# A change to a kernel

A Trainium2 kernel in raw Bass. Each change is traced through the code before it is run; then its result is given, and at the end why.

## The inputs

From the reference program:

~~~python
D_MODEL = 1024
BATCH = 1
SEQ = 512
DEPTH = 2
MEM_LEN = 256
N_BRANCH = 4
CHUNK = 64
EPS = 1e-6
MLSTM_HEADS = 4
MLSTM_HD = D_MODEL // (N_BRANCH * MLSTM_HEADS)
MLSTM_W = MLSTM_HEADS * MLSTM_HD
CONV_WIDTH = 4
GLA_HEADS = 4
GLA_DK = D_MODEL // (2 * N_BRANCH * GLA_HEADS)
GLA_DV = D_MODEL // (N_BRANCH * GLA_HEADS)
GLA_QK_W = GLA_HEADS * GLA_DK
GLA_V_W = GLA_HEADS * GLA_DV
GLA_RANK = 16
GLA_TAU = 16.0
S5_GROUP = 16
S5_GROUPS = D_MODEL // (N_BRANCH * S5_GROUP)
S5_W = S5_GROUPS * S5_GROUP
S5_STATE = 64
S5_DT_MIN = 0.001
S5_DT_MAX = 0.1
HGRN_HEADS = 4
HGRN_DK = D_MODEL // (N_BRANCH * HGRN_HEADS)
HGRN_W = HGRN_HEADS * HGRN_DK
XATTN_HEADS = 4
XATTN_HD = D_MODEL // XATTN_HEADS
MLP_HIDDEN = 4 * D_MODEL
MIX_SPLIT_WIDTHS = (
    MLSTM_W, MLSTM_W, MLSTM_W, MLSTM_HEADS, MLSTM_HEADS, MLSTM_W,
    GLA_QK_W, GLA_QK_W, GLA_V_W, GLA_RANK, GLA_V_W,
    S5_W,
    HGRN_W, HGRN_W, HGRN_W, HGRN_W,
    N_BRANCH * D_MODEL,
)
~~~

The reference program's inputs, by name, type and shape:

~~~text
x: float32 [1, 512, 1024]
mem: float32 [1, 256, 1024]
norm_mix: float32 [2, 1024]
w_in: float32 [2, 1024, 7192]
mlstm_conv_w: float32 [2, 4, 512]
mlstm_conv_b: float32 [2, 512]
mlstm_i_bias: float32 [2, 4]
mlstm_f_bias: float32 [2, 4]
mlstm_norm: float32 [2, 256]
gla_w_a2: float32 [2, 16, 128]
gla_b_a: float32 [2, 128]
gla_norm: float32 [2, 256]
s5_lam_re: float32 [2, 16, 64]
s5_lam_im: float32 [2, 16, 64]
s5_b_re: float32 [2, 16, 64, 16]
s5_b_im: float32 [2, 16, 64, 16]
s5_c_re: float32 [2, 16, 16, 64]
s5_c_im: float32 [2, 16, 16, 64]
s5_d: float32 [2, 16, 16]
s5_log_step: float32 [2, 16]
s5_w_glu: float32 [2, 256, 512]
s5_b_glu: float32 [2, 512]
hgrn_lb_logits: float32 [2, 256]
hgrn_norm: float32 [2, 256]
w_branch: float32 [2, 4, 256, 1024]
w_out: float32 [2, 1024, 1024]
norm_xattn: float32 [2, 1024]
norm_mem: float32 [2, 1024]
xattn_w_q: float32 [2, 1024, 1024]
xattn_w_kv: float32 [2, 1024, 2048]
xattn_w_o: float32 [2, 1024, 1024]
norm_mlp: float32 [2, 1024]
mlp_w1: float32 [2, 1024, 4096]
mlp_w2: float32 [2, 4096, 1024]
norm_final: float32 [1024]
~~~

## The kernel

This version passes the check below. Parts that the changes do not touch are left out, as marked.

~~~python
from contextlib import ExitStack
import numpy as np
import concourse.bass as bass
from concourse import mybir
F32 = mybir.dt.float32
F32R = mybir.dt.float32r
I32 = mybir.dt.int32
ALU = mybir.AluOpType
ACT = mybir.ActivationFunctionType
P = 128
D = 1024
KC = D // P
SEQ = 512
DEPTH = 2
MEM = 256
CH = 64
NCH = SEQ // CH
TT = SEQ // P
EPS = 1e-6
HD = 64
GDK = 32
RANK = 16
S5_T = 4
S5_N = SEQ // S5_T
S5_TILES = 8
HIDDEN = 4 * D
BW = 256
# ... lines 28 to 30 left out
PI = float(np.pi)
COL = {}
# ... lines 33 to 39 left out
PROW = {}
_at = 0
for _name, _n in (("norm_mix", 8), ("norm_xattn", 8), ("norm_mem", 8), ("norm_mlp", 8), ("mlstm_conv_w", 16),
                  ("mlstm_conv_b", 4), ("mlstm_norm", 2), ("gla_norm", 2), ("hgrn_norm", 2), ("s5_d", 2),
                  ("gla_b_a", 1), ("s5_b_glu", 4), ("lb0", 2), ("lb1", 2), ("s5_lam_re", 8), ("s5_lam_im", 8),
                  ("norm_final", 8), ("if_bias", 1), ("step", 8), ("hg_c0", 2), ("hg_c1", 2)):
    PROW[_name] = _at
    _at += _n
NROW = _at
# ... lines 49 to 55 stand in the diff
LEVELS = [0, 32, 16, 8, 4, 2, 1]
def shape_constants():
    c = np.zeros((P, NCONST), np.float32)
    def put(name, a):
        at, n = CCOL[name]
        c[:a.shape[0], at:at + n] = a
    r = np.arange(P)
    put("ident", np.eye(P, dtype=np.float32))
    put("head_mean", (r[:, None] // HD == r[None, :] // HD).astype(np.float32) / HD)
    put("mean", np.full((P, P), 1.0 / D, np.float32))
    put("ones", np.ones((P, 64), np.float32))
    t = np.arange(CH)
    put("neg", np.where(r[:, None] % CH <= t[None, :], 0.0, NEG).astype(np.float32))
    put("reset", np.broadcast_to((np.arange(SEQ) % CH != 0).astype(np.float32), (P, SEQ)))
    pair = np.zeros((4, 2, P), np.float32)
    head = np.zeros((4, 4, 64), np.float32)
# ... lines 72 to 74 left out
    both = np.zeros((P, 2, 256), np.float32)
# ... lines 76 to 78 left out
    put("pair_sel", both.reshape(P, 512))
    four = np.zeros((4, 32, 256), np.float32)
    four[:, 0:4] = head.reshape(4, 256)
    put("head_sel", four.reshape(P, 256))
    put("parity", np.stack([(r // 16) % 2 == 0, (r // 16) % 2 == 1], 1).astype(np.float32))
    pick = np.zeros((P, 36), np.float32)
    for g in range(4):
        for h in range(4):
# ... lines 87 to 92 stand in the diff
    for n, w in enumerate(LEVELS):
        if w == 0:
            m[:, n] = s == tt
        else:
            m[:, n] = (s // (2 * w) == tt // (2 * w)) & (s % (2 * w) < w) & (tt % (2 * w) >= w)
    return c, m.reshape(P, -1)
def block_order():
    order = [(n, "full") for n in ("r_i", "g_v", "r_f", "r_q", "g_qk", "g_r", "r_g", "gate3_0", "m_q", "m_k", "m_v", "m_o",
                                   "branch3_0", "gate3_1", "branch3_1", "gate3_2", "branch3_2", "gate3_3", "branch3_3", "s_u")]
    order += [(f"{what}1_{c}", "full") for c in range(4) for what in ("gate", "branch")]
# ... lines 103 to 116 left out
UNIT, UNITS = {}, []
# ... lines 118 to 127 left out
def is_last(u):
    name, part = UNITS[u]
    return part == units_of(name) - 1
ALL_UNITS = DEPTH * NUNIT
# ... lines 132 to 134 left out
PER_LAYER = dict(
# ... lines 136 to 140 left out
    hg_gate_in=4, hg_kq_ready=1, s5_sin_in=2, th_ready=38, values_ready=10, gl_kq_ready=2, gl_gate_in=3, narrow_in=32, narrow_vector=2, narrow_tensor=3,
    hg_exp=8, hg_kt_ready=2, mlstm_cin_ready=4, s5_sin_ready=1, head_squares=6, head_factors=12, y_hi=8, gl_exp=8,
    mlstm_mth_ready=4, mlstm_a1=2, gl_kt_ready=1, s5_u_ready=2, mlstm_stack_ready=5, mlstm_rows_split=4, mlstm_rows_out=5,
    mlstm_mex_ready=1, mlstm_mbd_ready=1, s5_xp_zero=2, s5_ct_ready=2, s5_bt_ready=4, s5_sq=2, s5_tanh=2,
# ... lines 145 to 151 stand in the diff
    attn_mx_ready=4, attn_p_ready=16, attn_osplit_ready=8, up_squared=32, up_ready=32, unscaled_hi=8,
    unscaled_ready=8)
def build(nc, ins, out):
    (x, mem, norm_mix, w_in, mlstm_conv_w, mlstm_conv_b, mlstm_i_bias, mlstm_f_bias, mlstm_norm, gla_w_a2, gla_b_a,
# ... lines 156 to 158 left out
    mem_scratch = nc.dram_tensor("mem_scratch", (P, KC * MEM), F32, kind="Internal").ap()
    ctx = ExitStack()
    with ctx:
        def sb(name, shape, dt=F32):
            return ctx.enter_context(nc.sbuf_tensor(name, shape, dt))
        X = sb("x_t", [P, KC, SEQ])
        Hhi = sb("h_hi", [P, KC, SEQ], F32R)
        Hlo = sb("h_lo", [P, KC, SEQ], F32R)
        merged_at = nc.sbuf_base
        MG = sb("merged", [P, KC, SEQ])
        MG_R = nc.alloc_sbuf_tensor_at("merged_split", [P, KC, SEQ], F32R, offset=merged_at)
# ... lines 170 to 174 left out
        YR = sb("work", [P, 8 + 33, 512])
# ... lines 176 to 178 left out
        KTlo = nc.alloc_sbuf_tensor_at("keys_lo", [P, KC, MEM], F32R, offset=phases_at)
        GROWS = nc.alloc_sbuf_tensor_at("gate_rows", [P, 2048], F32R, offset=phases_at)
        AROWS, BROWS = GROWS[:, 0:512], GROWS[:, 512:768]
        head_sel = GROWS[:, 768:1280].rearrange("p (h a m) -> p h a m", h=4, a=2)
        pair_sel = GROWS[:, 1280:1792].rearrange("p (n j m) -> p n j m", n=2, j=2)
        TH = sb("gate_t", [P, 2, SEQ])
        CO = sb("consts_sb", [P, NCONST])
        LM = sb("masks_sb", [P, len(LEVELS), CH], I32)
        PTA = sb("params_all", [P, DEPTH, NROW])
# ... lines 188 to 191 left out
        R = lambda a, n=1: YR[:, 8 + a:8 + a + n, :]
        flat = lambda ap: ap.rearrange("p a b -> p (a b)")
        LP = R(25)[0:36, 0, :]
        NW = R(31)[:, 0, 0:192].rearrange("p (k c) -> p k c", k=KC)
        NWS = R(31)[:, 0, 256:512].rearrange("p (k c) -> p k c", k=KC)
        NT = R(30)[:, 0, :]
        Rf = lambda a, n: flat(R(a, n))
        def const(name):
            at, n = CCOL[name]
            return CO[:, at:at + n]
        ident, head_mean, mean_w = const("ident"), const("head_mean"), const("mean")
        ones64, neg_mask, reset = const("ones"), const("neg"), const("reset")
        parity = const("parity")
        now = [0]
        col = lambda name, n=0, ahead=0: PTA[:, now[0] + ahead, PROW[name] + n:PROW[name] + n + 1]
        colr = lambda name, n, parts: PTA[parts, now[0], PROW[name] + n:PROW[name] + n + 1]
        def of_layer(s, count):
            return s, count + now[0] * PER_LAYER[s.name]
        def psum_set(name):
            n = now[0] * NBLOCK + BLOCK[name]
            return n % 2, n // 2
# ... lines 213 to 219 stand in the diff
            shape[axis] = n
            return a.to_broadcast(shape)
        def sem(name):
            return ctx.enter_context(nc.semaphore(name))
# ... lines 224 to 239 left out
        nw_in, narrow_v, narrow_pe = sem("narrow_in"), sem("narrow_vector"), sem("narrow_tensor")
        y_act, y_hi, y_ready = sem("y_act"), sem("y_hi"), sem("y_ready")
        mg_ready, mghi_ready, mgs_ready = sem("mg_ready"), sem("mghi_ready"), sem("mg_split_ready")
        x_ready = sem("x_ready")
        values_ready = sem("values_ready")
        VALUES_AT = {"hg": 4, "gl": 8, "mlstm": 10}
        class Mixer:
            def __init__(self, pre, tiles, dk, q, k, v, g, gr, e, xx, att, kt, state, o, sq, gscale, oscale, norm):
                self.pre, self.J, self.dk, self.gscale, self.oscale, self.norm = pre, tiles, dk, gscale, oscale, norm
                self.W = tiles * SEQ
                self.Q, self.K, self.Gc = Rf(q, tiles), Rf(k, tiles), Rf(g, tiles)
                self.V = Rf(v, 2).rearrange("p (t c) -> p t c", t=TT)
                self.GR = R(gr, 2)
                self.E = [Rf(e + tiles * i, tiles) for i in range(2)]
                self.X = [Rf(xx + tiles * i, tiles) for i in range(2)]
                self.att = Rf(att, 2)
                self.KT = Rf(kt, tiles).rearrange("p (t c) -> p t c", t=TT)
                self.per = P // dk
                self.S = Rf(state, 2)[:, :tiles * 7 * HD].rearrange("p (j c v) -> p j c v", j=tiles, c=7)
# ... lines 259 to 261 left out
                self.d_ready, self.e_ready, self.x_ready = sem(pre + "_diff"), sem(pre + "_exp"), sem(pre + "_x")
                self.lev_done, self.picked = sem(pre + "_scores"), sem(pre + "_picked")
                self.within, self.kd_ready = sem(pre + "_within_chunks"), sem(pre + "_kdecay_ready")
                self.kt_done, self.kt_ready = sem(pre + "_kt_done"), sem(pre + "_kt_ready")
                self.kv_done, self.s_ready = sem(pre + "_kv_done"), sem(pre + "_state_ready")
                self.o_done = sem(pre + "_o_done")
            def score_bank(self, level, h):
# ... lines 269 to 278 stand in the diff
        MONES = R(4)[:, 0, 64:128]
        WORK = YR[:, :, :].rearrange("p a b -> p (a b)")
        def ones_and_values(rows, t, h):
            one, v = 512 * (8 + 4) + 64, 512 * (8 + 5) + t * BW + HD * h
            return WORK[rows, one:2 * v - one].rearrange("p (a s) -> p a s", a=2)[:, :, 0:64]
        MQK = [R(a)[:, 0, :] for a in (9, 0, 1, 2)]
        MTHG = [R(16 + j)[:, 0, :] for j in range(4)]
        MBD = Rf(14, 4).rearrange("p (h t s) -> p h t s", h=4, t=TT)
        MATT = Rf(18, 2).rearrange("p (b c) -> p b c", b=2)
        MKT = Rf(20, 2).rearrange("p (t j b v) -> p t j b v", t=TT, j=2, b=2)
        MS = [Rf(a, 2)[:, 0:7 * 128].rearrange("p (c v) -> p c v", c=7) for a in (22, 28)]
# ... lines 290 to 292 left out
        MAW = Rf(32, 1)[:, 0:256].rearrange("p (t c) -> p t c", t=TT)
# ... lines 294 to 298 left out
        XP = Rf(0, 4).rearrange("p (r t u c) -> p r u t c", r=2, u=S5_T, t=8)
        CL = Rf(0, 4).rearrange("p (r j t c) -> p r j t c", r=2, j=S5_T, t=8)
        BT = Rf(8, 4).rearrange("p (t r s) -> p t r s", t=8, r=2)
        U4 = YR[:, 5:7, :].rearrange("p a b -> p (a b)").rearrange("p (t n) -> p t n", t=8)
        KST = Rf(16, 2).rearrange("p (j t c) -> p j t c", j=S5_T, t=8)
        SW = [Rf(20 + 2 * n, 2).rearrange("p (t n) -> p t n", t=8) for n in range(2)]
        TB = [PHASES[:, 1024 * n:1024 * n + 1024].rearrange("p (t n) -> p t n", t=8) for n in range(2)]
        SZ = [Rf(4, 2), Rf(6, 2)]
        ST = [Rf(12, 2), Rf(14, 2), Rf(18, 2)]
        SX = [Rf(28 + 2 * n, 2).rearrange("p (t n) -> p t n", t=8) for n in range(2)]
        UU = R(26, 2)
        T4 = [Rf(20, 2), Rf(28, 2)]
        GATE_AHEAD = {(2, 1): R(10, 2), (2, 2): R(12, 2), (0, 1): R(30, 2)}
        WGLU = Rf(8, 2).rearrange("p (k c) -> p k c", k=2)
# ... lines 313 to 317 left out
        s_names = ("prm", "sin_in", "sin_ready", "xp_zero", "xp_ready", "cp_ready", "ct_done", "ct_ready", "bt_done", "bt_ready", "kk_done", "kk_ready",
                   "cl_ready", "u_ready", "w_done", "u4_in", "x_ready", "y_done", "wglu_in", "ys_ready", "sq", "poly", "tanh",
# ... lines 320 to 323 left out
        MBASE = Rf(28, 4).rearrange("p (k m) -> p k m", k=KC)
        MMhi = YS_R[:, 28:32, :].rearrange("p a b -> p (a b)").rearrange("p (k m) -> p k m", k=KC)
        MMlo = YS_R[:, 32:36, :].rearrange("p a b -> p (a b)").rearrange("p (k m) -> p k m", k=KC)
        MMX = Rf(16, 4).rearrange("p (k m) -> p k m", k=KC)
        KThi = YS_R[:, 36:40, :].rearrange("p a b -> p (a b)").rearrange("p (k m) -> p k m", k=KC)
# ... lines 329 to 331 left out
        PB = [Rf(0, 2).rearrange("p (t m) -> p t m", t=TT), Rf(2, 2).rearrange("p (t m) -> p t m", t=TT)]
# ... lines 333 to 345 left out
        FB = [G[(DEPTH * NBLOCK - 2) % 2], G[(DEPTH * NBLOCK - 1) % 2], M[0:2], M[2:4]]
# ... lines 347 to 352 left out
        block = ctx.enter_context(nc.Block())
        def chained(eng, chain):
            count = {}
            def do(ins, s=None):
                s = chain if s is None else s
                count[s.name] = count.get(s.name, 0) + 1
                ins.then_inc(s, 1)
                eng.wait_ge(s, count[s.name])
# ... lines 361 to 371 left out
        def _(sp):
            sp.dma_start(CO[:, 0:P], consts[:, 0:P]).then_inc(p_x[0], 16)
            for t in range(TT):
                sp.dma_start(R(2 * t, 2).rearrange("p a b -> p (a b)"), x[0, t * P:(t + 1) * P, :]).then_inc(p_x[t], 16)
                if t == 0:
                    sp.wait_ge(p_vec, 1)
                    sp.dma_start(Rf(24, 1)[0:KC, 0:P], norm_mix[0].rearrange("(a b) -> a b", b=P)).then_inc(p_x[0], 16)
            def param_rows(l, landed):
                stage = Rf(24 + l, 1)[:, 0:P]
                for name, src in (("norm_mix", norm_mix), ("norm_xattn", norm_xattn), ("norm_mem", norm_mem),
# ... lines 382 to 384 left out
                    n = src.shape[1] // P
                    sp.dma_start(stage[PROW[name]:PROW[name] + n, :],
                                 src[l].rearrange("(a b) -> a b", b=P)).then_inc(landed, 16)
                    yield
                sp.dma_start(stage[PROW["mlstm_conv_w"]:PROW["mlstm_conv_w"] + 16, :],
                             mlstm_conv_w[l].rearrange("k (a b) -> (k a) b", b=P)).then_inc(landed, 16)
                yield
                sp.dma_start(stage[PROW["s5_d"]:PROW["s5_d"] + 2, :],
                             s5_d[l].rearrange("(a g) h -> a (g h)", a=2)).then_inc(landed, 16)
                yield
                for name, src in (("s5_lam_re", s5_lam_re), ("s5_lam_im", s5_lam_im)):
                    sp.dma_start(stage[PROW[name]:PROW[name] + 8, :],
                                 src[l].rearrange("(t a) q -> t (a q)", a=2)).then_inc(landed, 16)
                    yield
                for m in range(2):
                    sp.dma_start(stage[PROW[f"lb{m}"]:PROW[f"lb{m}"] + 2, :],
                                 hgrn_lb_logits[m].rearrange("(a b) -> a b", b=P)).then_inc(landed, 16)
                    yield
                sp.dma_start(stage[PROW["norm_final"]:PROW["norm_final"] + 8, :],
                             norm_final.rearrange("(a b) -> a b", b=P)).then_inc(landed, 16)
                yield
                r = PROW["if_bias"]
# ... lines 407 to 410 left out
                for a in range(2):
                    src = s5_log_step[l].rearrange("(t a) -> a t", a=2)[a:a + 1, :]
                    sp.dma_start(SM[64 * a:64 * a + 64, 16 + 8 * l:24 + 8 * l],
                                 src.to_broadcast([64, 8]), allow_slow_non_contiguous=True).then_inc(landed, 16)
                    yield
            for L in range(DEPTH):
                now[0] = L
                for unit, (name, part) in enumerate(UNITS):
                    u = L * NUNIT + unit
                    row = part * 2 * P
                    def rows(src, c, r0=0):
                        return src[r0 + row:r0 + row + 2 * P, c:c + BW]
                    if name.startswith("branch"):
                        b, c = int(name[6]), int(name[8])
                        src = w_branch[L][b, :, c * BW:(c + 1) * BW]
                    elif name == "g_qk":
                        src = rows(w_in[L], COL["g_q"])
                    elif name in COL:
                        src = rows(w_in[L], COL[name])
                    elif name.startswith("gate"):
                        src = rows(w_in[L], COL["gates"] + int(name[4]) * D + int(name[6]) * BW)
                    elif name.startswith("out"):
                        src = rows(w_out[L], int(name[3]) * BW)
                    elif name.startswith("kv"):
                        src = rows(xattn_w_kv[L], int(name[2]) * BW)
                    elif name.startswith("q"):
                        src = rows(xattn_w_q[L], int(name[1]) * BW)
                    elif name.startswith("o"):
                        src = rows(xattn_w_o[L], int(name[1]) * BW)
                    elif name.startswith("up"):
                        src = rows(mlp_w1[L], (4 * int(name[2]) + int(name[4])) * BW)
                    else:
                        src = rows(mlp_w2[L], int(name[6]) * BW, int(name[4]) * D)
                    if u >= RING:
# ... lines 445 to 452 stand in the diff
                    if u == 4:
                        sp.dma_start(CO[:, P:], consts[:, P:]).then_inc(p_dma, 16)
                    if u == 8:
                        sp.dma_start(R(20, 4).rearrange("p (t a) b -> p t (a b)", t=2),
                                     mem[0].rearrange("(t p) d -> p t d", p=P)).then_inc(p_rows, 16)
                        sp.dma_start(LM[:, :, :], level_masks.rearrange("p (l c) -> p l c", c=CH)).then_inc(p_rows, 16)
# ... lines 459 to 479 left out
                    if (name, part) in U4_AFTER:
                        i4 = U4_AFTER.index((name, part))
                        if i4 == 0:
# ... lines 483 to 485 left out
                        for uu in range(S5_T):
                            j = S5_T - 1 - uu
                            src = UU[32 * i4:32 * i4 + 32, :, :].rearrange("p f (j n) -> p f j n", j=S5_T)[:, :, j, :]
                            sp.dma_start(U4[32 * uu:32 * uu + 32, i4::4, :], src).then_inc(ss["u4_in"], 16)
# ... lines 490 to 492 left out
                    if (name, part) == ("branch2_3", 0):
                        sp.wait_ge(p_out, 16)
                        sp.wait_ge(*of_layer(at["base_free"], 1))
                        sp.dma_start(Rf(28, 4), mem_scratch).then_inc(at["mem_base_in"], 16)
# ... lines 497 to 510 left out
        def _(pe):
            def mm(o, w, a, start=True, stop=True):
                return pe.matmul(o, w, a, start=start, stop=stop, skip_group_check=True)
            def parts(name, hi, lo, kind="fm", n=SEQ, ready=None, ready_at=0):
# ... lines 515 to 518 left out
                for un in range(units):
# ... lines 520 to 523 left out
                    for reg in range(nt):
                        for k in range(kcs):
# ... lines 526 to 538 left out
                            else:
                                per = 2 if nt == 4 else 1
                                o = G[s][reg // per][:, (reg % per) * BW:(reg % per) * BW + BW]
                                tok = slice(reg * P, reg * P + P)
# ... lines 543 to 546 left out
                            for q, (a, b) in enumerate(ops):
                                i = mm(o, a, b, start=start and q == 0, stop=last and q == 2)
# ... lines 549 to 561 left out
            def norm(n):
                pe.wait_ge(*of_layer(sq_used, 7 * n + 7))
                mm(M[3][:, :], mean_w, NS).then_inc(ms_done, 1)
            def norm_tokens(n, bank):
                pe.wait_ge(*of_layer(sq_used, 7 * n + 7))
# ... lines 567 to 572 stand in the diff
                    if m.J == 2:
                        pe.wait_ge(*of_layer(m.g_ready, 5))
                    else:
                        pe.wait_ge(*of_layer(head_rs, 4))
                else:
                    pe.wait_ge(*of_layer(m.x_ready, l))
# ... lines 579 to 585 stand in the diff
                    rows = slice(m.dk * (h % m.per), m.dk * (h % m.per) + m.dk)
                    base = (h // m.per) * SEQ
                    for c in range(NCH):
                        at_ = m.score_cols(h) + (c // 2) * CH
                        tok = slice(base + c * CH, base + c * CH + CH)
                        late = qq[rows, tok]
                        if l:
                            late = late.rearrange("p (n a c) -> p n a c", a=2, c=LEVELS[l])[:, :, 1, :]
                        i = mm(m.score_bank(l, h)[64 * (c % 2):64 * (c % 2) + 64, at_:at_ + n], kk[rows, tok], late)
# ... lines 595 to 607 stand in the diff
                    for c in range(NCH):
                        p0 = 64 * (c % 2)
                        at_ = (h // m.per) * 256 + (c // 2) * HD
                        i = mm(M[2 + c % 2][r0:r0 + m.dk, at_:at_ + HD], m.KT[p0:p0 + 64, c // 2, m.dk * h:m.dk * h + m.dk],
                               m.V[p0:p0 + 64, c // 2, HD * h:HD * h + HD])
                i.then_inc(m.kv_done, 1)
            def outputs(m):
                pe.wait_ge(*of_layer(m.s_ready, 2))
                for j in range(2):
                    for t in range(TT):
                        for a in range(2):
# ... lines 619 to 625 stand in the diff
                    pe.wait_ge(*of_layer(m.within, j + 1))
                    for c in range(1, NCH):
                        for h in (2 * j, 2 * j + 1):
                            rows = slice(64 * (h % 2), 64 * (h % 2) + 64)
                            jt, r0 = h // m.per, m.dk * (h % m.per)
                            at_ = (c // 2) * CH
                            i = mm(M[2 * (c % 2) + j][rows, at_:at_ + CH], m.S[r0:r0 + m.dk, jt, c - 1, :],
                                   m.Q[r0:r0 + m.dk, jt * SEQ + c * CH:jt * SEQ + (c + 1) * CH], start=False, stop=True)
                    i.then_inc(m.o_done, 1)
            def head_norm(n, sq):
                for j in range(2):
                    pe.wait_ge(*of_layer(head_sq, 2 * n + j + 1))
                    mm(M[2 + j][:, :], head_mean, sq[:, j, :]).then_inc(head_ms, 1)
# ... lines 639 to 649 left out
            def x_columns(t, ks, bank):
                for k in ks:
                    i = pe.transpose(bank(k)[:, t * P:(t + 1) * P], Rf(2 * t + k // 4, 1)[:, (k % 4) * P:(k % 4 + 1) * P], ident)
                return i
            def params(l):
                pe.wait_ge(p_x[1] if l else p_rows, 16 * 22 if l else 16 * 23)
                pe.transpose(M[l][:, 0:P], Rf(24 + l, 1)[:, 0:P], ident).then_inc(p_pe, 1)
            def mem_columns():
                pe.wait_ge(p_vec, 9)
                for n in range(4):
                    for k in range(2):
                        for t in range(2):
                            kc = 2 * n + k
                            i = pe.transpose(M[n][:, k * 256 + t * P:k * 256 + (t + 1) * P],
                                             Rf(20 + 2 * t + kc // 4, 1)[:, (kc % 4) * P:(kc % 4 + 1) * P], ident)
# ... lines 665 to 668 left out
            pe.transpose(G[0][0][:, 0:P], Rf(24, 1)[:, 0:P], ident).then_inc(p_pe, 1)
# ... lines 670 to 677 left out
            for L in range(DEPTH):
# ... lines 679 to 704 left out
                pe.wait_ge(*of_layer(narrow_v, 1))
                for k in range(KC):
                    g = k % 4
                    i = mm(M[3][32 * g:32 * g + 32, :], NWS[:, k, :], X[:, k, :], start=k < 4, stop=k >= 4)
# ... lines 709 to 712 left out
                pe.wait_ge(*of_layer(narrow_v, 2))
                mm(M[3][0:36, :], const("if_sel"), NT).then_inc(narrow_pe, 1)
                pe.wait_ge(*of_layer(params_in, 16 * 8))
                mm(M[2][:, :], WA2[:, :], NT).then_inc(narrow_pe, 1)
# ... lines 717 to 782 left out
                for j in range(2):
                    mm(M[1 + j][:, :], pair_sel[:, 0, j, :], AROWS).then_inc(ms["ib_done"], 1)
                    if j:
                        pe.wait_ge(*of_layer(ms["rows_out"], 1))
                    mm(M[3 if j == 0 else 0][:, :], pair_sel[:, 1, j, :], AROWS).then_inc(ms["aw_done"], 1)
# ... lines 788 to 792 left out
                for hp in range(2):
                    for j in range(2):
                        i = mm(M[hp][:, j * 256:j * 256 + 256], head_sel[:, 2 * j + hp, :, :], BROWS)
                    i.then_inc(ms["mex_mqk_done"], 1)
                for h in range(4):
                    rows = slice(64 * (h % 2), 64 * (h % 2) + 64)
                    for c in range(NCH):
                        tok = slice(c * CH, c * CH + CH)
                        at_ = (h // 2) * 256 + (c // 2) * CH
                        i = mm(M[2 + h % 2][64 * (c % 2):64 * (c % 2) + 64, at_:at_ + CH], MQK[2 + h // 2][rows, tok], MQK[h // 2][rows, tok])
# ... lines 803 to 813 left out
                for h in range(4):
                    rows = slice(64 * (h % 2), 64 * (h % 2) + 64)
                    for c in range(NCH):
                        p0 = 64 * (c % 2)
                        bank = M[2 * (c % 2) + h // 2]
                        at_ = (c // 2) * 128
                        w = MKT[p0:p0 + 64, c // 2, h // 2, h % 2, :]
                        i = mm(bank[rows, at_:at_ + 128].rearrange("p (a s) -> p a s", a=2), w, ones_and_values(slice(p0, p0 + 64), c // 2, h))
# ... lines 822 to 826 left out
                halves = [(hp, slice(64 * hp, 64 * hp + 64)) for hp in range(2)]
                for part in (1, 0):
                    for j in range(2):
                        for t in range(TT):
                            for hp, rows in halves:
                                h = 2 * j + hp
                                w = MV[:, t, HD * h:HD * h + HD] if part == 0 else ones64
                                mm(M[2 * part + j][rows, t * P:(t + 1) * P], w, MBD[:, hp * 2 + j, t, :], start=t == 0, stop=False)
                    for j in range(2):
                        for c in range(1, NCH):
                            for hp, rows in halves:
                                i = mm(M[2 * part + j][rows, c * CH:(c + 1) * CH], MS[j][rows, c - 1, 64 - 64 * part:128 - 64 * part],
                                       MQT[rows, j, c * CH:(c + 1) * CH], start=False, stop=True)
# ... lines 840 to 861 left out
                for f in range(2):
                    for t in range(4 * f, 4 * f + 4):
                        for u in range(S5_T):
                            for r in range(2):
                                i = mm(kk[32 * u:32 * u + 32, t, :], XP[:, r, u, t, :], CT[:, r, 32 * t:32 * t + 32],
# ... lines 867 to 876 left out
                for t in range(8):
                    for r in range(2):
                        at_ = (2 * (t // 4) + r) * S5_N
                        for a in range(2):
                            half = slice(64 * a, 64 * a + 64)
                            i = mm(M[t % 4][half, at_:at_ + S5_N], BT[:, t, r, half], U4[:, t, :])
# ... lines 883 to 886 left out
                branch_gemm(0, 3)
                gate_gemm(2, 0)
                gate_gemm(2, 1)
                pe.wait_ge(*of_layer(ss["cl_ready"], 1))
# ... lines 891 to 902 stand in the diff
                pe.wait_ge(*of_layer(ss["wglu_in"], 16))
                pe.wait_ge(*of_layer(ss["ge_ready"], 2))
                for n in range(4):
                    for k in range(2):
                        i = mm(M[n][:, :], WGLU[:, k, n * P:(n + 1) * P], GE[:, k, :], start=k == 0, stop=k == 1)
# ... lines 908 to 918 left out
                def attn_scores(h):
# ... lines 920 to 922 left out
                    for t in range(TT):
                        for k in (2 * h, 2 * h + 1):
                            for n, (q, kt) in enumerate(((Qhi, KThi), (Qhi, KTlo), (Qlo, KThi))):
                                i = mm(score_pair(h)[t // 2][:, (t % 2) * 256:(t % 2) * 256 + 256], q[:, k, t * P:(t + 1) * P],
# ... lines 927 to 945 left out
                def attn_out(h, k):
# ... lines 947 to 953 left out
                    (phi, plo), cols = PTB[h % 2], slice(h * 256 + k * P, h * 256 + (k + 1) * P)
                    for n, (v, p) in enumerate(((VMhi, phi), (VMlo, phi), (VMhi, plo))):
                        for m in range(2):
                            i = mm(out_pair(h)[k][:, :], v[:, m, cols], p[:, m, :], start=n == 0 and m == 0, stop=n == 2 and m == 1)
# ... lines 958 to 1002 left out
            for k in range(6):
                pe.wait_ge(u_hi, DEPTH * KC + k + 1)
                turned(k, (2, 3))
            for t in (0, 1):
                n = DEPTH * NBLOCK - 2 + t
# ... lines 1008 to 1010 left out
            pe.wait_ge(u_hi, DEPTH * KC + 7)
            turned(6, range(TT))
            pe.wait_ge(u_hi, DEPTH * KC + 8)
# ... lines 1014 to 1018 left out
        def _(act):
# ... lines 1020 to 1036 left out
            def squares(n, gain):
                for k in range(KC):
                    feed_past((f"out{k // 2}", f"o{k // 2}", f"down3_{k // 2}")[n - 1])
                    act.wait_ge(*of_layer(x_ready, (0, 0, 8, 40)[n] + k + 1))
# ... lines 1041 to 1148 left out
            for L in range(DEPTH):
# ... lines 1150 to 1265 left out
                for a in range(2):
                    rows = slice(64 * a, 64 * a + 4)
# ... lines 1268 to 1294 left out
                for a in range(2):
                    rows = slice(64 * a, 64 * a + 64)
# ... lines 1297 to 1324 left out
                for i4 in range(4):
                    for r in range(2):
                        src = M[i4][:, :].rearrange("p (f r n) -> p f r n", f=2, r=2)[:, :, r, :]
# ... lines 1328 to 1422 left out
                squares(3, "norm_mix" if L < DEPTH - 1 else "norm_final")
# ... lines 1424 to 1437 left out
        def _(dve):
            do = chained(dve, v_chain)
            def tt(o, a, b, op, s=None):
                do(dve.tensor_tensor(o, a, b, op), s)
# ... lines 1442 to 1446 left out
            def stt(o, a, sc, b, op0, op1, s=None):
                do(dve.scalar_tensor_tensor(out=o, in0=a, scalar=sc, in1=b, op0=op0, op1=op1), s)
# ... lines 1449 to 1452 left out
            def unscaled_low(gain, k, ahead):
                dve.wait_ge(u_hi, KC * (now[0] + ahead) + k + 1)
                stt(Ulo[:, k, :], X[:, k, :], col(gain, k, ahead), Uhi[:, k, :].bitcast(F32), ALU.mult, ALU.subtract, u_ready)
            def norm_low(n, gain, k0, k1):
                for k in range(k0, k1):
                    dve.wait_ge(*of_layer(hi_ready, 8 * n + k + 1))
                    stt(Hlo[:, k, :], X[:, k, :], col(gain, k), Hhi[:, k, :].bitcast(F32), ALU.mult, ALU.subtract, h_ready)
            def norm_out(gain):
                dve.wait_ge(*of_layer(rstd_ready, 2))
                for k in range(KC + 1):
                    if k < KC:
                        stt(TH[:, k % 2, :], X[:, k, :], col(gain, k), R(32)[:, 0, :], ALU.mult, ALU.mult, hx_ready)
                    if k:
                        dve.wait_ge(*of_layer(hi_ready, k))
                        stt(Hlo[:, k - 1, :], TH[:, (k - 1) % 2, :], 1.0, Hhi[:, k - 1, :].bitcast(F32), ALU.mult, ALU.subtract, h_ready)
            th_n = [0]
            def gate_out(name, dst, s=None):
                st, used = psum_set(name)
                for b in range(2):
                    th_n[0] += 1
                    dve.wait_ge(*of_layer(th_ready, th_n[0]))
                    stt(dst[:, b, :], TH[:, b, :], 1.0, G[st][b][:, :], ALU.add, ALU.mult, th_used)
                    dve.nop().then_inc(gemm_free[st], 1)
            def merge(n, c):
                s, used = psum_set(f"branch{n}_{c}")
                for b in range(2):
# ... lines 1479 to 1482 left out
                    if n == 3:
                        stt(MG[:, k, :], TH[:, b, :], 1.0, G[s][b][:, :], ALU.add, ALU.mult, th_used)
                        dve.nop().then_inc(gemm_free[s], 1)
                    else:
                        t = GATE_AHEAD.get((n, c), TH)
                        stt(t[:, b, :], t[:, b, :], 1.0, G[s][b][:, :], ALU.add, ALU.mult)
# ... lines 1489 to 1492 left out
            def level_diff(m, l):
                w = LEVELS[l]
                if l >= 3:
                    dve.wait_ge(*of_layer(m.x_ready, l - 2))
                g = m.Gc.rearrange("p (n a c) -> p n a c", a=2, c=w)
                e = m.E[l % 2].rearrange("p (n a c) -> p n a c", a=2, c=w)
# ... lines 1499 to 1502 left out
            def level_mul(m, l):
                w = LEVELS[l]
                dve.wait_ge(*of_layer(m.e_ready, l))
                if l >= 3:
# ... lines 1507 to 1519 stand in the diff
                        do(dve.copy_predicated(r(m.att[:, b * w:(b + 1) * w]), bc(LM[:, l, :], 1, w // CH), r(bank[:, 0:w])), m.picked)
                        continue
                    dst = m.att[:, b * w:(b + 1) * w].rearrange("p (n s a c) -> p n s a c", n=w // CH, a=2, c=LEVELS[l])[:, :, :, 1, :]
                    src = r(bank[:, 0:w])[:, :, 0:CH // 2].rearrange("p n (s c) -> p n s c", c=LEVELS[l])
                    mask = LM[:, l, :].rearrange("p (s a c) -> p s a c", a=2, c=LEVELS[l])[:, :, 1, :]
                    do(dve.copy_predicated(dst, bc(mask, 1, w // CH), src), m.picked)
            def last_decay(m):
                g = m.Gc.rearrange("p (c t) -> p c t", t=CH)
                e0 = m.E[0].rearrange("p (c t) -> p c t", t=CH)
                tt(e0, ends(m).to_broadcast([P, m.W // CH, CH]), g, ALU.subtract, m.d_ready)
            def decayed(m):
                dve.wait_ge(*of_layer(m.e_ready, 7))
                tt(m.E[0], m.E[0], m.K, ALU.mult, m.kd_ready)
            def decayed_queries(m):
                dve.wait_ge(*of_layer(m.e_ready, 8))
                do(dve.tensor_tensor(m.Q, m.Q, m.E[1], ALU.mult), m.s_ready)
            def states(m):
                dve.wait_ge(*of_layer(m.kv_done, 1))
                eg = m.E[1].rearrange("p (c t) -> p c t", t=CH)
                for c in range(7):
                    for jt in range(m.J):
                        kv = M[2 + c % 2][:, jt * 256 + (c // 2) * HD:jt * 256 + (c // 2) * HD + HD]
                        last = m.s_ready if (c, jt) == (6, m.J - 1) else None
                        if c == 0:
                            do(dve.tensor_copy(m.S[:, jt, 0, :], kv), last)
                        else:
                            stt(m.S[:, jt, c, :], m.S[:, jt, c - 1, :], eg[:, jt * NCH + c, CH - 1:CH], kv, ALU.mult, ALU.add, last)
            def branch_out(n, o, rs, order, gain, gate):
                for j in range(2):
                    dve.wait_ge(*of_layer(head_rs, 4 * order + 2 * j + 2))
                    stt(o[:, j, :], o[:, j, :], col(gain, j), rs[:, j, :], ALU.mult, ALU.mult)
                    gate(j)
                y_low(n, o)
            def y_low(n, o):
                for j in range(2):
                    dve.wait_ge(*of_layer(y_hi, 2 * BRANCH_NO[n] + j + 1))
                    b = YB[BRANCH_AT[n]]
                    stt(b[1][:, j, :], o[:, j, :], 0.5, b[0][:, j, :].bitcast(F32), ALU.mult, ALU.subtract, y_ready)
            def conv(j):
                dve.wait_ge(*of_layer(ms["cin_ready"], j + 1))
                ts(MQK[j], CIN[:, j, 3:515], col("mlstm_conv_w", 12 + j), col("mlstm_conv_b", j), ALU.mult, ALU.add)
                for k in range(3):
                    stt(MQK[j], CIN[:, j, k:k + SEQ], col("mlstm_conv_w", 4 * k + j), MQK[j], ALU.mult, ALU.add,
# ... lines 1563 to 1571 left out
            do(dve.tensor_copy(PTA[:, 0, 0:KC], G[0][0][:, 0:KC]), p_vec)
            XB = (M[0], M[1], M[2], M[3], G[1][0], G[1][1], M[0], M[1])
            for k in range(KC):
                dve.wait_ge(u_hi, k + 1)
                stt(Ulo[:, k, :], XB[k][:, :] if k % 2 else X[:, k, :], col("norm_mix", k), Uhi[:, k, :].bitcast(F32), ALU.mult, ALU.subtract,
                    u_ready)
                if k % 2:
                    do(dve.tensor_copy(X[:, k, :], XB[k][:, :]), p_vec)
                if k == 6:
                    add_squares(0, 1, 2)
            add_squares(0, 2, 8)
            for L in range(DEPTH):
# ... lines 1584 to 1592 stand in the diff
                    do(dve.tensor_copy(PTA[:, 0, PROW["step"]:PROW["step"] + 8], SM[:, 16:24]))
                    dve.wait_ge(p_act, 5)
                    for t in range(2):
                        do(dve.tensor_scalar(flat(R(20 + 2 * t, 2)), flat(R(20 + 2 * t, 2)), SM[:, 44 + t:45 + t], None, ALU.mult),
                           p_vec if t else None)
                    l0, l1 = PTA[:, 0, PROW["lb0"]:PROW["lb0"] + 2], PTA[:, 0, PROW["lb1"]:PROW["lb1"] + 2]
# ... lines 1599 to 1601 left out
                    do(dve.memset(PTA[:, 0, PROW["hg_c0"]:PROW["hg_c0"] + 2], NEG))
                    do(dve.memset(PTA[:, 0, PROW["hg_c1"]:PROW["hg_c1"] + 2], 0.0))
                    dve.wait_ge(p_pe, 11)
                    do(dve.tensor_copy(PTA[:, 1, :], M[1][:, 0:NROW]))
                    do(dve.tensor_copy(PTA[:, 1, PROW["step"]:PROW["step"] + 8], SM[:, 24:32]), p_vec)
                E0, E1, X0, X1 = hg.E[0], hg.E[1], hg.X[0], hg.X[1]
                dve.wait_ge(*of_layer(hg.gate_in, 3))
                stt(X0, E0, 0.0, E1, ALU.min, ALU.subtract, hg.g_ready)
                tt(hg.K, X0, E0, ALU.subtract, hg.g_ready)
                for j in range(2):
                    js = slice(j * SEQ, (j + 1) * SEQ)
                    do(dve.tensor_tensor(SM[:, 50 + j:51 + j], col("hg_c1", j), col("hg_c0", j), ALU.subtract))
                    ts(X1[:, js], X0[:, js], SM[:, 50 + j:51 + j], None, ALU.add, s=hg.g_ready)
                for j in range(2):
                    js = slice(j * SEQ, (j + 1) * SEQ)
                    ts(X0[:, js], X0[:, js], col("hg_c1", j), col("hg_c0", j), ALU.add, ALU.max)
                dve.wait_ge(*of_layer(hg.gate_in, 4))
                tt(X0, X0, X1, ALU.add)
# ... lines 1620 to 1625 stand in the diff
                level_diff(hg, 2)
                dve.wait_ge(*of_layer(narrow_pe, 1))
                tt(NT, M[3][:, :], R(32)[:, 0, :], ALU.mult, narrow_v)
                do(dve.memset(hg.att, 0.0))
                if L == 0:
                    dve.wait_ge(p_act, 6)
                    for n, name in enumerate(("hg_c0", "hg_c1")):
                        stt(PTA[:, 1, PROW[name]:PROW[name] + 2], PS[:, 22 + n, 0:2], 0.0, PS[:, 20 + n, 0:2], ALU.min, ALU.subtract)
                pr = lambda n: PS[:, n, :]
                re_, im_ = PTA[:, now[0], PROW["s5_lam_re"]:PROW["s5_lam_re"] + 8], PTA[:, now[0], PROW["s5_lam_im"]:PROW["s5_lam_im"] + 8]
# ... lines 1636 to 1642 left out
                stt(pr(2), pr(5), -6.28125, pr(2), ALU.mult, ALU.add)
                stt(pr(2), pr(5), -(2 * PI - 6.28125), pr(2), ALU.mult, ALU.add)
# ... lines 1645 to 1650 left out
                stt(R(30)[:, 0, :], R(30)[:, 0, :], 0.0, R(31)[:, 0, :], ALU.min, ALU.subtract)
# ... lines 1652 to 1678 left out
                do(dve.memset(gl.att, 0.0))
# ... lines 1680 to 1697 left out
                def silu_of(j):
                    dve.wait_ge(*of_layer(ms["mth_ready"], j + 1))
                    stt(MQK[j], MTHG[j], 1.0, MQK[j], ALU.add, ALU.mult)
# ... lines 1701 to 1713 left out
                for a in range(2):
                    rows = slice(64 * a, 64 * a + 64)
                    do(dve.tensor_copy(head_sel[rows, :, a, :], const("head_sel")[rows].rearrange("p (h m) -> p h m", h=4)))
                do(dve.tensor_copy(GROWS[:, 1280:1792], const("pair_sel")))
# ... lines 1718 to 1720 left out
                stt(LP[32:36, :], LP[32:36, :], 0.0, R(21)[32:36, 0, :], ALU.min, ALU.subtract, ms["v1"])
# ... lines 1722 to 1752 left out
                tt(ck(it), ck(bmr), SM[0:4, 52:60].unsqueeze(2).to_broadcast([4, NCH, CH]), ALU.add)
                tt(ck(wx), ck(st), ck(bmr)[:, :, CH - 1:CH].to_broadcast([4, NCH, CH]), ALU.add, ms["v1"])
# ... lines 1755 to 1788 left out
                for a in range(2):
                    dve.wait_ge(*of_layer(ms["stack_ready"], 1 + a))
                    rows, low = slice(64 * a, 64 * a + 4), slice(64 * a + 32, 64 * a + 36)
# ... lines 1792 to 1852 left out
                def inputs(r, at_):
# ... lines 1854 to 1857 left out
                    for a in range(2):
                        rows = slice(64 * a, 64 * a + 64)
# ... lines 1860 to 2091 left out
~~~

## The check

Each version is built for the chip and then run in the instruction-level simulator with its race detector on. The run must end, and the outputs must be finite and agree with the reference within bounds. A version can fail by a data race, a semaphore race, a deadlock, NaN or inf, wrong values, a read of memory that it has not written, or a refusal by the build. The simulator fills memory that was never written with NaN and refuses most reads of bytes that still belong to an earlier tile.

## Change 1, to the kernel above

~~~diff
--- before.py
+++ after.py
@@ -49,7 +49,7 @@
 CCOL = {}
 _at = 0
 for _name, _n in (("ident", 128), ("head_mean", 128), ("mean", 128), ("ones", 64), ("neg", 64), ("reset", 512),
-                  ("pair_sel", 512), ("head_sel", 256), ("parity", 2), ("if_sel", 36)):
+                  ("pair_sel", 512), ("head_sel", 256), ("parity", 2), ("in_pair", 2), ("if_sel", 36)):
     CCOL[_name] = (_at, _n)
     _at += _n
 NCONST = _at
@@ -87,6 +87,7 @@
             pick[32 * g + h, h] = 1.0
             pick[32 * g + 4 + h, 32 + h] = 1.0
     put("if_sel", pick)
+    put("in_pair", np.stack([(r // GDK) % 2 == n for n in range(2)], 1).astype(np.float32))
     m = np.zeros((P, len(LEVELS), CH), np.int32)
     s = r[:, None] % CH
     tt = t[None, :]
@@ -145,7 +146,7 @@
     s5_val_ready=2, mghi_ready=8, attn_mm_hi=8, sq_ready=24, attn_kqv_hi=24, attn_kt_ready=8, attn_q_ready=8, attn_vm_ready=8,
     attn_p_exp=16, attn_pt_hi=8, attn_pt_ready=8, attn_ohi_ready=8, up_relu=32, up_hi=32, hx_ready=8, h_ready=24, hg_decay_ready=5,
     th_used=38, hg_diff=13, s5_prm=1, hg_picked=14, hg_x=6, hg_kdecay_ready=1, hg_state_ready=2, y_act=8, y_ready=8,
-    gl_diff=13, gl_picked=28, gl_x=6, mlstm_cv_ready=4, mlstm_v1=3, gl_kdecay_ready=1, gl_state_ready=2,
+    gl_diff=13, gl_picked=10, gl_x=6, mlstm_cv_ready=4, mlstm_v1=3, gl_kdecay_ready=1, gl_state_ready=2,
     mlstm_ib_ready=4, mlstm_mex_v=2, mlstm_matt_ready=2, mlstm_mkt_ready=2, mlstm_ms_ready=2, mlstm_mh_ready=2,
     s5_cp_ready=2, s5_xp_ready=2, s5_kk_ready=6, s5_cl_ready=1, s5_x_ready=1, s5_ys_ready=2, s5_poly=2, s5_ge_ready=2,
     attn_base_free=1, mg_ready=8, mg_split_ready=8, attn_mmx=8, attn_mm_ready=8, x_ready=48, sq_used=21,
@@ -213,7 +214,8 @@
         def first_unit(name):
             return now[0] * NUNIT + UNIT[name]
         G = [[ctx.enter_context(nc.psum_tensor(f"gemm{s}{b}", [P, 512], F32)) for b in range(2)] for s in range(2)]
-        M = [ctx.enter_context(nc.psum_tensor(f"mix{b}", [P, 512], F32)) for b in range(4)]
+        MIX = ctx.enter_context(nc.psum_tensor("mix", [P, 4 * 512], F32))
+        M = [MIX[:, 512 * b:512 * b + 512] for b in range(4)]
         def bc(ap, axis, n):
             a = ap.unsqueeze(axis)
             shape = list(a.shape)
@@ -269,10 +271,13 @@
                 return M[2 * (level % 2) + h % 2] if self.J == 2 else M[h]
             def score_cols(self, h):
                 return (h // 2) * 256 if self.J == 2 else 0
-            def slot(self, h):
-                return (h % 2) * 2 + h // 2 if self.J == 2 else h
+            def place(self, h, t):
+                return ((h % 2) * 2 + h // 2) * 256 + t * CH if self.J == 2 else ((h // 2) * 8 + t * 2 + h % 2) * CH
+        def pair_bank(level):
+            return 2 - 2 * (level % 2)
         hg = Mixer("hg", 2, HD, 4, 2, 6, 0, 8, 10, 14, 18, 20, 22, 10, 12, 1.0, 0.5, "hgrn_norm")
         gl = Mixer("gl", 1, GDK, 26, 27, 28, 32, 30, 10, 12, 14, 20, 22, 12, 10, 1.0 / 16.0, GDK ** -0.5, "gla_norm")
+        KEYS = [Rf(21, 1), Rf(23, 1)]
         CIN = YR[:, 8:8 + 5, :].rearrange("p a b -> p (a b)")[:, 0:4 * 515].rearrange("p (j t) -> p j t", j=4)
         MV = Rf(5, 2).rearrange("p (t c) -> p t c", t=TT)
         MO = [R(8)[:, 0, :], R(7)[:, 0, :]]
@@ -445,8 +450,8 @@
                         wait_for_place(sp, u)
                     sp.dma_start(WR[:, u % RING, :].rearrange("p (k c) -> p k c", k=2),
                                  src.rearrange("(k p) c -> p k c", p=P)).then_inc(raw_in[u % RING], 16)
-                    if u == 8 or (L < DEPTH - 1 and (name, part) == ("up1_0", 0)):
-                        nl = L if u == 8 else L + 1
+                    if u == 12 or (L < DEPTH - 1 and (name, part) == ("up1_0", 0)):
+                        nl = L if u == 12 else L + 1
                         for what, wide, to in (("m_i", 8, 0), ("g_a", RANK, 8)):
                             src = w_in[nl][:, COL[what]:COL[what] + wide].rearrange("(k p) c -> p k c", p=P)
                             sp.dma_start(NW[:, :, to:to + wide], src, allow_slow_non_contiguous=True).then_inc(nw_in, 16)
@@ -567,6 +572,15 @@
                 for t in range(TT):
                     i = mm(bank[:, t:t + 1], NS[:, t * P:(t + 1) * P], mean_w[:, 0:1])
                 return i
+            def pair_scores(m, l):
+                pe.wait_ge(*of_layer(m.picked, max(4, l + 2)))
+                for c in range(NCH):
+                    for p in range(2):
+                        rows = slice(64 * p, 64 * p + 64)
+                        o = M[pair_bank(l) + p][64 * (c % 2):64 * (c % 2) + 64, (c // 2) * P:(c // 2 + 1) * P]
+                        i = mm(o.rearrange("p (h x) -> p h x", h=2)[:, :, 0:CH // 2], KEYS[l % 2][rows, c * CH:(c + 1) * CH],
+                               m.X[l % 2][rows, c * CH:(c + 1) * CH])
+                i.then_inc(m.lev_done, 1)
             def scores(m, l):
                 if l == 0:
                     pe.wait_ge(*of_layer(m.kq_ready, 3 - m.J))
@@ -579,7 +593,8 @@
                 if m.J == 2 and l >= 2:
                     pe.wait_ge(*of_layer(m.picked, 2 * (l - 1)))
                 if m.J == 1 and l >= 1:
-                    pe.wait_ge(*of_layer(m.picked, 4 * l))
+                    pair_scores(m, l)
+                    return
                 kk, qq = (m.K, m.Q) if l == 0 else (m.X[l % 2], m.X[l % 2])
                 n = CH if l == 0 else CH // 2
                 for h in range(4):
@@ -595,13 +610,15 @@
                 i.then_inc(m.lev_done, 1)
             def decayed_keys(m):
                 pe.wait_ge(*of_layer(m.kd_ready, 1))
-                pe.wait_ge(*of_layer(m.picked, 2 * 7 if m.J == 2 else 4 * 7))
+                pe.wait_ge(*of_layer(m.picked, 2 * 7 if m.J == 2 else 9))
                 for j in range(m.J):
                     for t in range(TT):
                         i = pe.transpose(M[j][:, t * P:(t + 1) * P], m.E[0][:, j * SEQ + t * P:j * SEQ + (t + 1) * P], ident)
                     i.then_inc(m.kt_done, 1)
             def state_in(m):
                 pe.wait_ge(*of_layer(m.kt_ready, m.J))
+                if m.J == 1:
+                    pe.wait_ge(*of_layer(m.picked, 10))
                 pe.wait_ge(*of_layer(values_ready, VALUES_AT[m.pre]))
                 for h in range(4):
                     r0 = m.dk * (h % m.per)
@@ -619,7 +636,7 @@
                             part = slice(64 * a, 64 * a + 64)
                             for h in (2 * j, 2 * j + 1):
                                 rows = slice(64 * (h % 2), 64 * (h % 2) + 64)
-                                at_ = m.slot(h) * 256 + t * CH
+                                at_ = m.place(h, t)
                                 i = mm(M[2 * a + j][rows, t * CH:(t + 1) * CH], m.V[part, t, HD * h:HD * h + HD], m.att[part, at_:at_ + CH], start=t == 0, stop=False)
                     i.then_inc(m.within, 1)
                 for j in range(2):
@@ -891,12 +908,15 @@
                 pe.wait_ge(*of_layer(ss["x_ready"], 1))
                 for f in range(2):
                     for j in range(S5_T):
-                        for i4 in range(4):
-                            t = 4 * f + i4
-                            mm(M[f][32 * i4:32 * i4 + 32, j * S5_N:(j + 1) * S5_N], KST[:, j, t, :], U4[:, t, :], start=j == 0, stop=False)
-                            for r in range(2):
-                                i = mm(M[f][32 * i4:32 * i4 + 32, j * S5_N + 1:(j + 1) * S5_N], CL[:, r, j, t, :], SX[r][:, t, 0:S5_N - 1],
-                                       start=False, stop=r == 1)
+                        for what in range(3):
+                            for i4 in range(4):
+                                t, r = 4 * f + i4, what - 1
+                                rows = slice(32 * i4, 32 * i4 + 32)
+                                if what == 0:
+                                    mm(M[f][rows, j * S5_N:(j + 1) * S5_N], KST[:, j, t, :], U4[:, t, :], start=j == 0, stop=False)
+                                else:
+                                    i = mm(M[f][rows, j * S5_N + 1:(j + 1) * S5_N], CL[:, r, j, t, :], SX[r][:, t, 0:S5_N - 1],
+                                           start=False, stop=r == 1)
                     i.then_inc(ss["y_done"], 1)
                 block = gate_parts(2, 2)
                 some(block, 2)
@@ -1507,13 +1527,37 @@
                     dve.wait_ge(*of_layer(m.lev_done, l - 1))
                 v = lambda ap: ap.rearrange("p (n a c) -> p n a c", a=2, c=w)
                 e, xx, k, q = v(m.E[l % 2]), v(m.X[l % 2]), v(m.K), v(m.Q)
+                if m.J == 1:
+                    if l == 1:
+                        tt(KEYS[l % 2], m.E[l % 2], m.K, ALU.mult)
+                    else:
+                        tt(v(KEYS[l % 2])[:, :, 0, :], e[:, :, 0, :], k[:, :, 0, :], ALU.mult)
+                    of_chunk = lambda ap: ap.rearrange("p (n s) c -> p n s c", s=CH // (2 * w))
+                    late = m.X[l % 2].rearrange("p (n h s c) -> p n h s c", h=2, s=CH // (2 * w), c=w)
+                    for h in range(2):
+                        stt(late[:, :, h, :, :], of_chunk(e[:, :, 1, :]), const("in_pair")[:, h:h + 1], of_chunk(q[:, :, 1, :]), ALU.mult,
+                            ALU.mult, m.x_ready if h else None)
+                    return
                 tt(xx[:, :, 0, :], e[:, :, 0, :], k[:, :, 0, :], ALU.mult)
                 tt(xx[:, :, 1, :], e[:, :, 1, :], q[:, :, 1, :], ALU.mult, m.x_ready)
             def pick(m, l):
                 dve.wait_ge(*of_layer(m.lev_done, l + 1))
-                nb = 2 if m.J == 2 else 4
-                w = 1024 // nb
-                for b in range(nb):
+                if m.J == 1:
+                    w = LEVELS[l]
+                    if l == 0:
+                        att = m.att.rearrange("p (j t h c) -> p j t h c", j=2, t=TT, h=2)
+                        for b in range(4):
+                            do(dve.copy_predicated(att[:, b // 2, :, b % 2, :], bc(LM[:, l, :], 1, TT),
+                                                   M[b][:, 0:256].rearrange("p (n c) -> p n c", c=CH)), m.picked)
+                        return
+                    b = pair_bank(l)
+                    dst = m.att.rearrange("p (n s a c) -> p n s a c", n=16, a=2, c=w)[:, :, :, 1, :]
+                    src = MIX[:, 512 * b:512 * b + 1024].rearrange("p (n c) -> p n c", n=16)[:, :, 0:CH // 2]
+                    mask = LM[:, l, :].rearrange("p (s a c) -> p s a c", a=2, c=w)[:, :, 1, :]
+                    do(dve.copy_predicated(dst, bc(mask, 1, 16), src.rearrange("p n (s c) -> p n s c", c=w)), m.picked)
+                    return
+                w = 512
+                for b in range(2):
                     bank = m.score_bank(l, b)
                     r = lambda ap: ap.rearrange("p (n c) -> p n c", c=CH)
                     if l == 0:
@@ -1584,9 +1628,6 @@
                 now[0] = L
                 th_n[0] = 0
                 norm_out("norm_mix")
-                dve.wait_ge(*of_layer(nw_in, 32))
-                do(dve.memset(NWS, 0.0))
-                tt(NWS[:, :, 0:24], NW, bc(PTA[:, L, PROW["norm_mix"]:PROW["norm_mix"] + KC], 2, 24), ALU.mult, narrow_v)
                 if L == 0:
                     dve.wait_ge(p_pe, 10)
                     do(dve.tensor_copy(PTA[:, 0, KC:], M[0][:, KC:NROW]))
@@ -1620,6 +1661,9 @@
                 for j in range(2):
                     js = slice(j * SEQ, (j + 1) * SEQ)
                     do(dve.tensor_tensor_scan(hg.Gc[:, js], reset, X0[:, js], 0.0, ALU.mult, ALU.add))
+                dve.wait_ge(*of_layer(nw_in, 32))
+                do(dve.memset(NWS, 0.0))
+                tt(NWS[:, :, 0:24], NW, bc(PTA[:, L, PROW["norm_mix"]:PROW["norm_mix"] + KC], 2, 24), ALU.mult, narrow_v)
                 gate_out("r_q", hg.Q.rearrange("p (j t) -> p j t", j=2))
                 do(dve.nop(), hg.g_ready)
                 level_diff(hg, 1)
~~~

### Trace

1. Hunks in order.
- `CCOL` gains `in_pair` (2 columns) before `if_sel`, and `put("in_pair", ...)` fills it.
- `gl_picked` goes from 28 to 10.
- `M` becomes four 512-column slices of one PSUM tensor `MIX`.
- `slot` becomes `place`; `pair_bank` is new; `KEYS` names work rows 21 and 23.
- The narrow-weight DMA moves from `u == 8` to `u == 12`.
- `pair_scores` is new, and the `m.picked` waits in `scores`, `decayed_keys` and `state_in` change.
- The S5 output matmuls are reordered within a bank.
- `level_mul` and `pick` gain J == 1 paths.
- The DVE block that builds `NWS` moves behind the hg scans.

2. Constants. `NCONST` was 384+64+64+512+512+256+2+36 = 1830 and becomes 1832, 8 bytes more per partition. `sp.dma_start(CO[:, P:], consts[:, P:])` carries the new columns. DVE reads `reset`, in the same DMA, in the hg scans long before any gl `level_mul`, so `in_pair` has landed by then. `(r // GDK) % 2 == n` gives rows 0-31 and 64-95 to n = 0 and the others to n = 1. Those are heads 0, 2 and heads 1, 3. Correct.

3. PSUM. `G` holds four banks and `MIX` holds 4*512*4 = 8 KiB, four banks, eight in total. Each `M[b]` starts at 2 KiB * b inside `MIX`, so each matmul output stays in one bank. `M[3][:, :]` and `M[0:2]` work on a list of APs.

4. Are the J == 1 operands written correctly? Take l = 1, w = 32. `KEYS[1]` is written over all 512 columns. `late` views `X[1]` as n=8, h=2, s=1, c=32. `of_chunk(e[:, :, 1, :])` is [P,8,1,32], the same shape. At l = 3, w = 8: e late is [P,32,8], split to [P,8,4,8], and `late[:, :, h]` is [P,8,4,8]. At l = 6, w = 1: s = 32, shapes [P,8,32,1]. Both values of h cover all 512 columns. The scalar is a [P,1] fp32 in SBUF. All SBUF inputs start at partition 0, so no pair starts in different quadrants.

5. For l = 2 only the early half of `KEYS[0]` is written, yet `pair_scores` loads all 64 columns. Is the other half NaN? Row 21 is the second half of `hg.KT` (`kt`=20, two tiles), written in full earlier in the layer. It is finite, and PE ordered itself on it with `kt_ready` in `state_in(hg)`. A stationary column affects only its own output partition. A late key's partition is masked off by `(s % (2 * w) < w)`, so those values never reach `att`. Later even levels leave older finite products there. Row 23 is full after l = 1.

6. Do rows 21 and 23 still hold live data in the gl phase? gl has tiles = 1: its `KT` is row 20, and its `S` takes 448 columns of row 22. `E` is 10-11, `X` 12-13, `att` 14-15, so none overlaps. For hg, `S` reaches column 384 of row 23 and PE reads it in `outputs(hg)`. gl's `E[1]` is row 11, inside `hg.o` (rows 10-11), and gl's `X` lies on `hg.sq`, so the printed layout needs gl levels to wait for hg's output stage. That stage follows `o_done`. The explicit order of the calls is left out.
`R(21)[32:36, 0, :]` is read later by the `LP` statement. Its writer is left out. It cannot hold its value across hg, since `hg.KT` fills row 21; whether it is written after the gl levels cannot be seen.

7. `pair_scores` geometry. The moving operand has 64 columns, h-major 2 x 32. The output view of 128 columns is (h, 64) cut to 32, also 64 elements. Contraction runs over 64 rows, and the zeroed queries remove the other head. Pair p's rows start at 64p and write bank `pair_bank(l)+p`. Different row tiles thus write different banks, which the Trainium skill's PSUM page requires for simultaneous TensorE writes. Every matmul is start and stop, so clearing has_written bits loses no sum.

8. Bank reuse. Level 0 uses banks 0-3. l = 1 uses 0,1 after picked 4; l = 2 uses 2,3 after max(4,4) = 4. l = 3 reuses 0,1 after 5, which includes pick(1). l = 6 reuses 2,3 after 8, pick(4). `decayed_keys` writes M[0] after 9, which includes pick(5), the last read of banks 0,1. `state_in` writes M[2], M[3] after 10, pick(6). A pick of banks 2,3 running beside a write of bank 0 is in other banks.

9. Counts. Picked: four at level 0 plus six gives 10 = `gl_picked`. `x_ready` increments only at h = 1: six, equal to `gl_x=6`. `lev_done` still gets one per level. `level_mul` for l >= 3 waits `lev_done >= l - 1`, so level l-2, the last reader of `X[l % 2]` and `KEYS[l % 2]`, is done. At l = 2 neither has had a gl reader.

10. Pick layout. Source unit n = 8p + 2t + h, 64 columns each, first 32 taken. The destination uses n=16 with late positions `[:, :, :, 1, :]`, and `place` returns ((h//2)*8 + t*2 + h%2)*64, the same index. Level 0: `att[:, b // 2, :, b % 2, :]` is [P,4,64] and M[b][:, 0:256] is [P,4,64]. That gives the same place. The read spans two banks; the Trainium skill's advanced page says trn2 may read multiple PSUM banks in one instruction. The J == 2 path keeps w = 512, two banks, and `place` equals the old `slot * 256 + t * CH`.

11. S5 reorder. For j = 0, what = 0 starts quadrant i4 of bank f. Each clear touches only that quadrant, since the output is 32 partitions. Then r = 0 and r = 1 accumulate. For j = 1 the bits are clear, so KST overwrites and CL adds. The order per element is KST, r0, r1 as before. The last `i` is what = 2, i4 = 3, and TensorE completes matmuls in order.

12. Narrow move. Does `nw_in` deadlock? u = 12 is the first unit of `r_q` (four units per block). Its place depends on units before 12, which r_i, g_v and r_f consume. DVE waits `nw_in` only after `hg.gate_in` 4. `narrow_v` still counts NWS as 1 and NT as 2. PE's `pe.wait_ge(*of_layer(narrow_v, 1))` must stand behind the r_f product, or PE and DVE would wait on each other; the lines in front (679 to 704) are left out. DVE already put `gate_out("r_q")` and `level_diff(hg, 2)` before the second narrow step, which fits a late place but does not prove it. Row 31 is outside hg's rows 0-23; NW survives until the DVE read, and the GR use of row 31 belongs to `g_r`, a later block.

13. Weighing. No printed line breaks. The riskiest new accesses are the `KEYS` rows, closed against hg and gl by the row map, with the writer of `R(21)[32:36]` unseen. Next is the moved NWS block against PE's unseen order. Waits, counts, layouts and bank order of the new scores all close. The forecast is a pass.

Verdict before the run: it passes the check (chance of passing: 81 in 100).

### Result

The version passed the check.

## Why change 1 passed

A near version read memory that it had not written, or went out of bounds:

~~~text
RuntimeError: Attempt to read data for sbuf tensor work (id: 14) accessed memory that's potentially conflicting with
  - work_split_51 (line 177, 
~~~

From that version to this one:

~~~diff
--- before.py
+++ after.py
@@ -1529,5 +1529,8 @@
                 e, xx, k, q = v(m.E[l % 2]), v(m.X[l % 2]), v(m.K), v(m.Q)
                 if m.J == 1:
-                    tt(v(KEYS[l % 2])[:, :, 0, :], e[:, :, 0, :], k[:, :, 0, :], ALU.mult)
+                    if l == 1:
+                        tt(KEYS[l % 2], m.E[l % 2], m.K, ALU.mult)
+                    else:
+                        tt(v(KEYS[l % 2])[:, :, 0, :], e[:, :, 0, :], k[:, :, 0, :], ALU.mult)
                     of_chunk = lambda ap: ap.rearrange("p (n s) c -> p n s c", s=CH // (2 * w))
                     late = m.X[l % 2].rearrange("p (n h s c) -> p n h s c", h=2, s=CH // (2 * w), c=w)
~~~

The tightest place is `KEYS[l % 2][rows, c * CH:(c + 1) * CH]` in `pair_scores`. It loads all 64 columns of a chunk, while a level above 1 writes only the early halves.

For l = 1, `KEYS[1]` is work row 23. `tt(KEYS[l % 2], m.E[l % 2], m.K, ALU.mult)` writes all 512 columns, so levels 3 and 5 also find the whole row written as `work`. `KEYS[0]` needs no such line: row 21 is the second row of `hg.KT`, which `state_in(hg)` reads across both rows earlier in the layer.

The near version wrote only early halves at l = 1. `hg.S` has 2*7*64 = 896 columns from row 22, so it ends at column 384 of row 23. Late columns 416-447 and 480-511 were left with their earlier owner. `MHID[1][1]`, which is `YS_R[:, 24:32, :]`, covers rows R(16) to R(23) and is written later in a layer than `MMhi`, so it is the likely owner behind `work_split_51`. The message names neither the reader nor the columns; the l = 1 `pair_scores` load is the likely reader.

The rule is the check's own: most reads of bytes that still belong to an earlier tile are refused. The arithmetic did not need those keys, since the mask keeps only `(s % (2 * w) < w)`. What stale bytes would do on a chip is not run.

The trace in hindsight. The forecast was right. Step 5 decided it, with `hg.KT` for row 21 and "Row 23 is full after l = 1". It asked only about NaN, not about which name owns the late bytes, so it did not show why the full write at l = 1 is needed. Steps 6 and 12 left the order of the gl calls after hg's output, the writer of `R(21)[32:36]` and PE's place for the `narrow_v` wait to left-out lines. The pass settles for the simulator that these neither deadlock nor race nor spoil values; it settles nothing about the chip.

To carry over. When a matmul loads a full block of which a step writes only half, check for every buffer of the rotation that the other half was last written under the same tensor name, column by column.
